# A change to a kernel

A Trainium2 kernel in Tile for eight cores. Each change is traced through the code before it is run; then its result is given, and at the end why.

## The inputs

From the reference program:

~~~python
D_MODEL = 1024
BATCH = 1
SEQ = 2048
DEPTH = 1
CHUNK = 64
D_MIX = D_MODEL
EPS = 1e-5
NEG = -1e30
F_FLOOR = 1e-6
A_DK = 128
A_DV = 128
A_WIDTH = D_MIX // 2
A_HEADS = A_WIDTH // A_DV
A_CHUNK = 16
POOL_WINDOWS = (2, 4, 8, 16)
B_GROUPS = 4
B_WIDTH = D_MIX // 4
B_GDIM = B_WIDTH // B_GROUPS
C_WIDTH = D_MIX - A_WIDTH - B_WIDTH
C_HEAD_DIM = 64
C_Q_HEADS = C_WIDTH // C_HEAD_DIM
C_KV_HEADS = 2
C_KV_WIDTH = C_KV_HEADS * C_HEAD_DIM
WINDOW = 128
N_PREV_CHUNKS = WINDOW // CHUNK - 1
D_IN = 3 * A_WIDTH + B_WIDTH + C_WIDTH + 2 * C_KV_WIDTH + D_MIX
ALPHA = (2.0 * DEPTH) ** 0.25
BETA = (8.0 * DEPTH) ** -0.25
kernel_name = 'hybrid_hgrn2_pool_swa_sink_deepnorm'
_drawn_inputs = setup_float32
def setup_float32(seed: int = 0) -> dict:
    key = jax.random.key(0)
    ks = jax.random.split(key, 12)
    f32 = jnp.float32
    x = jax.random.normal(ks[0], (BATCH, SEQ, D_MODEL), f32)
    w_in = jax.random.normal(ks[1], (DEPTH, D_MODEL, D_IN), f32) * D_MODEL ** -0.5
    b_in = 0.02 * jax.random.normal(ks[2], (DEPTH, D_IN), f32)
    lb_logits = 0.5 * jax.random.normal(ks[3], (DEPTH, A_WIDTH), f32)
    a_norm_gain = 1.0 + 0.05 * jax.random.normal(ks[4], (DEPTH, A_WIDTH), f32)
    pool_w = jax.random.normal(ks[5], (DEPTH, B_GROUPS, B_GDIM, B_GDIM), f32) * B_GDIM ** -0.5
    pool_scale = 1.0 + 0.05 * jax.random.normal(ks[6], (DEPTH, B_WIDTH), f32)
    attn_sinks = 0.5 * jax.random.normal(ks[7], (DEPTH, C_Q_HEADS), f32)
    w_out = jax.random.normal(ks[8], (DEPTH, D_MIX, D_MODEL), f32) * (D_MIX ** -0.5) * BETA
    b_out = 0.02 * jax.random.normal(ks[9], (DEPTH, D_MODEL), f32)
    ln_gain = 1.0 + 0.05 * jax.random.normal(ks[10], (DEPTH, D_MODEL), f32)
    ln_bias = 0.02 * jax.random.normal(ks[11], (DEPTH, D_MODEL), f32)
    return {'x': x, 'w_in': w_in, 'b_in': b_in, 'lb_logits': lb_logits,
            'a_norm_gain': a_norm_gain, 'pool_w': pool_w, 'pool_scale': pool_scale,
            'attn_sinks': attn_sinks, 'w_out': w_out, 'b_out': b_out,
            'ln_gain': ln_gain, 'ln_bias': ln_bias}
def setup_float32(seed=0):
    import zlib
    import numpy as np
    out = dict(_drawn_inputs(seed))
    spreads = {}
    factors = {'b_in': 6.34,
     'a_norm_gain': 5.684,
     'pool_scale': 8.0,
     'attn_sinks': 8.0,
     'b_out': 3.5,
     'ln_bias': 2.835}
    for name, (base, spread) in spreads.items():
        noise = np.random.default_rng([zlib.crc32(name.encode()), seed]).standard_normal(out[name].shape)
        drawn = base * np.exp(spread * noise) if base else spread * noise
        out[name] = __import__('jax').numpy.asarray(drawn.astype(out[name].dtype))
    for name, factor in factors.items():
        out[name] = (out[name] * factor).astype(out[name].dtype)
    return out
def setup_inputs():
    return {k: jnp.asarray(v).astype(jnp.bfloat16) for k, v in setup_float32(0).items()}
~~~

## The kernel

This version passes the check below. Lines that stand in the diff are not repeated here, as marked.

~~~python
from concourse import bass, mybir
from concourse.replica_groups import PhysicalAddress, get_dma_mask_from_physical, logical_to_physical_core_id
DT = mybir.dt
# ... lines 4 to 9 stand in the diff
HALO = 64
D = 1024
KT = D // 128
EPS = 1e-5
F_FLOOR = 1e-6
# ... lines 15 to 20 stand in the diff
    nc = tc.nc
    bf, f32, i32 = DT.bfloat16, DT.float32, DT.int32
    out = outs[0]
    x = ins["x"][0]
    w_in = ins["w_in"][0].rearrange("(k p) e -> p k e", p=128)
    b_in = ins["b_in"]
# ... lines 27 to 33 stand in the diff
            return cp.tile(shape, dtype, name=name)
        xn = sb([128, 2, D], bf, "xn")
# ... lines 36 to 103 stand in the diff
        xm = sb([128, 32], f32, "xm")
        V.tensor_tensor(xo[:], si[:], ti[:], op=ALU.bitwise_xor)
        V.tensor_tensor(gt[:], ti[:], si[:], op=ALU.is_gt)
        V.tensor_tensor(xm[:], xo[:], gt[:], op=ALU.mult)
        deq = sb([128, 32], f32, "deq")
        V.tensor_single_scalar(deq[:], xo[:], 0.0, op=ALU.is_equal)
# ... lines 110 to 117 stand in the diff
        V.tensor_scalar(mr[:], rk[:], pidf[:], None, op0=ALU.is_lt)
        omr = sb([128, 8], f32, "omr")
        V.tensor_scalar(omr[:], mr[:], -1.0, 1.0, op0=ALU.mult, op1=ALU.add)
# ... lines 121 to 313 stand in the diff
            for c in range(4):
                T.matmul(
                    ps[:, c, :],
                    lhsT=qcT[kv * 64:(kv + 1) * 64, c, :, :],
                    rhs=kcT[kv * 64:(kv + 1) * 64, c * 64:c * 64 + 128],
                    start=True, stop=True,
                )
            V.tensor_scalar(ps[:, 0, 0:64], ps[:, 0, 0:64], negm0[:], None, op0=ALU.add)
            sps.append(ps)
        mx = sb([128, 2, 4], f32, "mx")
# ... lines 324 to 348 stand in the diff
                for g in range(2):
                    T.matmul(
                        oc[g * 64:(g + 1) * 64, kv, c * 64:(c + 1) * 64],
                        lhsT=vc[:, c, kv * 64:(kv + 1) * 64],
# ... lines 353 to 440 stand in the diff
                if rank == 0:
                    cc.wait_entry_barrier(synchronizes=[yall])
                    total = sum(
                        bin(get_dma_mask_from_physical(logical_to_physical_core_id(arm.logical + r, arm.node_id_4), me)).count("1")
                        for r in range(1, NCORE)
# ... lines 446 to 458 stand in the diff
~~~

## The check

Each version is built for the chip and then run in the instruction-level simulator with its race detector on. The run must end, and the outputs must be finite and agree with the reference within bounds. A version can fail by a data race, a semaphore race, a deadlock, NaN or inf, wrong values, a read of memory that it has not written, or a refusal by the build. The simulator fills memory that was never written with NaN and refuses most reads of bytes that still belong to an earlier tile. Tile gives a tile its slot at its first write; tiles of one tag take their slots in the order in which the code first writes them, while other ready work may be reordered; a deadlock over slots is found when the kernel is built. The race detector takes semaphore waits and drains, with what follows from them, as order. Queue order serves between TensorE's matmuls and transposes, except in the row-tile case below; on another engine it does not order a compute instruction's write after an earlier compute instruction's read, whatever the distance. It also counts as data races, when nothing orders them, two engines on one PSUM bank and 32-partition quadrant, reads included; two matmuls from different row tiles of one tiling mode into one bank and quadrant; and two Pool instructions in which different Q7 cores both read or both write the same 16 partitions, the cores being counted from each operand's start partition. A wait on an engine's compute instruction covers its earlier compute instructions. Most reads of SBUF or PSUM bytes last written under another tensor's name are refused, padding included.

## Change 1, to the kernel above

~~~diff
--- before.py
+++ after.py
@@ -4,6 +4,7 @@
 ALU = mybir.AluOpType
 ACTF = mybir.ActivationFunctionType
 AX = mybir.AxisListType
+ET = mybir.EngineType
 NCORE = 8
 SEQ = 2048
 TOK = SEQ // NCORE
@@ -15,6 +16,7 @@
 NEG = -1e30
 ALPHA = 2.0 ** 0.25
 OFF_Q, OFF_F, OFF_I, OFF_U, OFF_QC, OFF_KC, OFF_VC, OFF_Z = 0, 512, 1024, 1536, 1792, 2048, 2176, 2304
+R_Q, R_F, R_I, R_U, R_KC, R_VC, R_Z, R_GAIN, R_PS, R_BOUT, R_QC, NROW = 0, 4, 8, 12, 16, 17, 18, 26, 30, 32, 40, 42
 def input_shard_spec():
     return {}
 def kernel(tc, ins, outs):
@@ -27,7 +29,11 @@
     w_out = ins["w_out"][0].rearrange("(k p) e -> p k e", p=128)
     V, S, G, T, Y = nc.vector, nc.scalar, nc.gpsimd, nc.tensor, nc.sync
     pid = nc.partition_id()
-    with tc.sbuf_pool(name="c", bufs=1) as cp, tc.sbuf_pool(name="r", bufs=2) as rp, tc.psum_pool(name="ps", bufs=8) as pp:
+    with (
+        tc.sbuf_pool(name="c", bufs=1) as cp,
+        tc.psum_pool(name="ps", bufs=8) as pp,
+        tc.manual_schedule(engines={ET.PE, ET.Activation, ET.DVE, ET.Pool, ET.SP}),
+    ):
         def bank(shape, dtype=f32):
             return pp.tile(shape, dtype, name="bank")
         def sb(shape, dtype, name):
@@ -36,68 +42,85 @@
         xh = sb([HALO, D], bf, "xh")
         w = sb([128, KT, 3328], bf, "w")
         wo = sb([128, KT, D], bf, "wo")
-        Y.dma_start(out=xn[:], in_=x[bass.ds(pid * TOK, TOK), :].rearrange("(t p) d -> p t d", p=128))
-        Y.dma_start(out=xh[:], in_=x[bass.ds((pid * TOK + (SEQ - HALO)) % SEQ, HALO), :])
+        vrow = sb([NROW, 128], bf, "vrow")
+        sinks = sb([128, 2], bf, "sinks")
+        pw = sb([128, 2, 128], bf, "pw")
+        lng = sb([128, D], bf, "lng")
+        lnb = sb([128, D], bf, "lnb")
+        LV = (1, 2, 4, 8, 16, 32, 64)
+        KQ = sb([128, 16, 1024], bf, "KQ")
+        kk, qq = KQ[:, 0, :], KQ[:, 1, :]
+        Kl = {1: kk, **{2 * h: KQ[:, 2 + i, :] for i, h in enumerate(LV)}}
+        Ql = {h: KQ[:, 9 + i, :] for i, h in enumerate(LV)}
+        q128 = sb([128, 1024], bf, "q128")
+        Ql[128] = q128[:]
+        yall = KQ[:].rearrange("p a b -> p (a b)")[:, 0:7 * 2 * D].rearrange("p (r t d) -> p r t d", r=7, t=2)
+        fT = sb([128, 2048], f32, "fT")
+        Tl, off = {}, 0
+        for h in (1, *(2 * h for h in LV)):
+            Tl[h] = fT[:, off:off + 1024 // h]
+            off += 1024 // h
+        diag = fT[:].bitcast(bf)[:, 0:28 * 128].rearrange("p (i m) -> p i m", m=128)
+        for tt in range(2):
+            Y.dma_start(out=xn[:, tt, :], in_=x[bass.ds(pid * TOK + tt * 128, 128), :])
         def load_w(a, b):
             Y.dma_start(out=w[:, :, a:b], in_=w_in[:, :, a:b])
         load_w(OFF_F, OFF_F + 256)
         load_w(OFF_F + 256, OFF_F + 512)
-        load_w(OFF_Q, OFF_Q + 512)
-        load_w(OFF_U, OFF_QC)
+        Y.dma_start(out=xh[:], in_=x[bass.ds((pid * TOK + (SEQ - HALO)) % SEQ, HALO), :])
+        rows = lambda v: v.rearrange("(a b) -> a b", b=128)
+        S.dma_start(out=vrow[0:26, :], in_=rows(b_in[0, :]))
+        S.dma_start(out=vrow[R_GAIN:R_GAIN + 4, :], in_=rows(ins["a_norm_gain"][0, :]))
+        S.dma_start(out=vrow[R_PS:R_PS + 2, :], in_=rows(ins["pool_scale"][0, :]))
+        S.dma_start(out=vrow[R_BOUT:R_BOUT + 8, :], in_=rows(ins["b_out"][0, :]))
+        S.dma_start(
+            out=vrow[R_QC:R_QC + 2, :].rearrange("g (k d) -> g k d", k=2),
+            in_=b_in[0, OFF_QC:OFF_QC + 256].rearrange("(k g d) -> g k d", k=2, g=2),
+        )
+        load_w(OFF_I, OFF_I + 256)
+        load_w(OFF_I + 256, OFF_I + 512)
+        load_w(OFF_Q, OFF_Q + 256)
+        load_w(OFF_Q + 256, OFF_Q + 512)
+        load_w(OFF_KC, OFF_Z)
         for g in range(2):
             for kv in range(2):
                 d0, s0 = OFF_QC + g * 128 + kv * 64, OFF_QC + kv * 128 + g * 64
                 Y.dma_start(out=w[:, :, d0:d0 + 64], in_=w_in[:, :, s0:s0 + 64])
-        load_w(OFF_KC, OFF_Z)
-        load_w(OFF_I, OFF_I + 512)
-        load_w(OFF_Z, OFF_Z + 512)
-        load_w(OFF_Z + 512, OFF_Z + 1024)
-        Y.dma_start(out=wo[:, 0:4, :], in_=w_out[:, 0:4, :])
-        Y.dma_start(out=wo[:, 4:8, :], in_=w_out[:, 4:8, :])
-        NV = 27
-        vrow = sb([NV, 128], bf, "vrow")
-        G.dma_start(out=vrow[0:4, :], in_=b_in[0, OFF_F:OFF_F + 512].rearrange("(a b) -> a b", b=128))
-        G.dma_start(out=vrow[4:8, :], in_=b_in[0, OFF_Q:OFF_Q + 512].rearrange("(a b) -> a b", b=128))
-        G.dma_start(out=vrow[8:10, :], in_=b_in[0, OFF_U:OFF_U + 256].rearrange("(a b) -> a b", b=128))
-        G.dma_start(
-            out=vrow[10:12, :].rearrange("g (k d) -> g k d", k=2),
-            in_=b_in[0, OFF_QC:OFF_QC + 256].rearrange("(k g d) -> g k d", k=2, g=2),
-        )
-        G.dma_start(out=vrow[12:13, :], in_=b_in[0, OFF_KC:OFF_KC + 128].rearrange("(a b) -> a b", b=128))
-        G.dma_start(out=vrow[13:21, :], in_=b_in[0, OFF_Z:OFF_Z + 1024].rearrange("(a b) -> a b", b=128))
-        G.dma_start(out=vrow[21:25, :], in_=ins["a_norm_gain"][0, :].rearrange("(a b) -> a b", b=128))
-        G.dma_start(out=vrow[25:27, :], in_=ins["pool_scale"][0, :].rearrange("(a b) -> a b", b=128))
-        sinks = sb([128, 2], bf, "sinks")
         for g in range(2):
-            G.dma_start(
+            Y.dma_start(
                 out=sinks[g * 64:(g + 1) * 64, :],
                 in_=ins["attn_sinks"][0, :].rearrange("(k g) -> g k", g=2)[g].partition_broadcast(64),
             )
-        pw = sb([128, 2, 128], bf, "pw")
-        V.memset(pw[:], 0.0)
-        for g in range(4):
-            r = (g % 2) * 64
-            G.dma_start(out=pw[r:r + 64, g // 2, r:r + 64], in_=ins["pool_w"][0, g])
-        bia = sb([128, 512], bf, "bia")
-        G.dma_start(out=bia[:], in_=b_in[0, OFF_I:OFF_I + 512].partition_broadcast(128))
-        bvc = sb([128, 128], bf, "bvc")
-        G.dma_start(out=bvc[:], in_=b_in[0, OFF_VC:OFF_VC + 128].partition_broadcast(128))
-        bout = sb([128, D], bf, "bout")
-        G.dma_start(out=bout[:], in_=ins["b_out"][0, :].partition_broadcast(128))
-        lng = sb([128, D], bf, "lng")
-        G.dma_start(out=lng[:], in_=ins["ln_gain"][0, :].partition_broadcast(128))
-        lnb = sb([128, D], bf, "lnb")
-        G.dma_start(out=lnb[:], in_=ins["ln_bias"][0, :].partition_broadcast(128))
+        load_w(OFF_U, OFF_QC)
+        for i in range(4):
+            load_w(OFF_Z + i * 256, OFF_Z + (i + 1) * 256)
+        SC = sb([128, 8, 128], bf, "SC")
+        V.memset(SC[:].bitcast(f32), 0.0)
         ident = sb([128, 128], bf, "ident")
         G.memset(ident[:], 0.0)
         G.affine_select(
             out=ident[:], in_=ident[:], compare_op=ALU.not_equal, fill=1.0, base=0,
             pattern=[[-1, 128]], channel_multiplier=1,
         )
+        G.memset(pw[:], 0.0)
+        for half in range(2):
+            r = half * 64
+            Y.dma_start(
+                out=pw[r:r + 64, :, r:r + 64],
+                in_=ins["pool_w"][0].rearrange("(t h) i o -> h i t o", h=2)[half],
+            )
         si = sb([128, 32], i32, "si")
         ti = sb([128, 32], i32, "ti")
+        rk = sb([128, 8], f32, "rk")
+        tpos = sb([128, 16], f32, "tpos")
+        iw = sb([128, 2], f32, "iw")
         G.iota(si[:], pattern=[[0, 32]], base=0, channel_multiplier=1)
         G.iota(ti[:], pattern=[[1, 32]], base=0, channel_multiplier=0)
+        G.iota(rk[:], pattern=[[1, 8]], base=0, channel_multiplier=0, allow_small_or_imprecise_dtypes=True)
+        G.iota(tpos[:], pattern=[[1, 16]], base=1, channel_multiplier=0, allow_small_or_imprecise_dtypes=True)
+        for g, win in enumerate((2, 4, 8, 16)):
+            r = (g % 2) * 64
+            G.memset(iw[r:r + 64, g // 2:g // 2 + 1], 1.0 / win)
         V.tensor_single_scalar(si[:], si[:], 31, op=ALU.bitwise_and)
         xo = sb([128, 32], i32, "xo")
         gt = sb([128, 32], f32, "gt")
@@ -110,8 +133,6 @@
         masks = sb([128, 5, 32], DT.uint8, "masks")
         for j in range(5):
             V.tensor_single_scalar(masks[:, j, :], xm[:], float(2 ** j), op=ALU.is_ge)
-        rk = sb([128, 8], f32, "rk")
-        G.iota(rk[:], pattern=[[1, 8]], base=0, channel_multiplier=0, allow_small_or_imprecise_dtypes=True)
         pidf = sb([128, 1], f32, "pidf")
         V.tensor_copy(pidf[:], rk[:, bass.ds(pid, 1)])
         mr = sb([128, 8], f32, "mr")
@@ -121,193 +142,146 @@
         has_prev = mr[:, 0:1]
         negm0 = sb([128, 1], f32, "negm0")
         V.tensor_scalar(negm0[:], omr[:, 0:1], NEG, None, op0=ALU.mult)
-        iw = sb([128, 2], f32, "iw")
-        for g, win in enumerate((2, 4, 8, 16)):
-            r = (g % 2) * 64
-            G.memset(iw[r:r + 64, g // 2:g // 2 + 1], 1.0 / win)
-        tpos = sb([128, 16], f32, "tpos")
-        G.iota(tpos[:], pattern=[[1, 16]], base=1, channel_multiplier=0, allow_small_or_imprecise_dtypes=True)
         rc = sb([128, 2, 16], f32, "rc")
         for tl in range(2):
             V.tensor_copy(rc[:, tl, :], tpos[:])
         V.reciprocal(rc[:], rc[:])
+        riw = sb([128, 2], f32, "riw")
+        V.reciprocal(riw[:], iw[:])
         for tl in range(2):
             V.tensor_scalar(rc[:, tl, :], rc[:, tl, :], omr[:, 0:1], iw[:, tl:tl + 1], op0=ALU.mult, op1=ALU.max)
-        lv = (1, 2, 4, 8, 16)
-        qL = {h: sb([128, 1024], bf, f"qL{h}") for h in lv}
-        kL = {h: sb([128, 1024], bf, f"kL{h}") for h in lv[1:]}
-        for t_ in list(qL.values()) + list(kL.values()):
-            nc.any.memset(t_[:], 0.0)
-        SC = sb([128, 8, 128], bf, "SC")
-        nc.any.memset(SC[:], 0.0)
+            V.tensor_scalar(rc[:, tl, :], rc[:, tl, :], riw[:, tl:tl + 1], None, op0=ALU.mult)
         xT = sb([128, KT, HALO + TOK], bf, "xT")
-        for tt in range(2):
+        def x_tile(tt):
             pt = bank([128, KT, 128], bf)
             for k in range(KT):
                 T.transpose(pt[:, k, :], xn[:, tt, k * 128:(k + 1) * 128], ident[:])
-            V.tensor_copy(xT[:, 0:4, HALO + tt * 128:HALO + (tt + 1) * 128], pt[:, 0:4, :])
-            S.copy(xT[:, 4:8, HALO + tt * 128:HALO + (tt + 1) * 128], pt[:, 4:8, :])
+            c0 = HALO + tt * 128
+            V.tensor_copy(xT[:, 0:4, c0:c0 + 128], pt[:, 0:4, :])
+            S.copy(xT[:, 4:8, c0:c0 + 128], pt[:, 4:8, :])
+        x_tile(0)
+        x_tile(1)
+        xTm = xT[:, :, HALO:HALO + TOK]
+        vb = sb([128, NROW], f32, "vb")
+        pt = bank([128, NROW], bf)
+        T.transpose(pt[:], vrow[:], ident[0:NROW, 0:NROW])
+        V.tensor_copy(vb[:], pt[:])
+        nvb = sb([128, 4], f32, "nvb")
+        V.tensor_scalar(nvb[:], vb[:, R_F:R_F + 4], -1.0, None, op0=ALU.mult)
+        def proj_T(col, dst_ps, rhs=None):
+            for k in range(KT):
+                T.matmul(dst_ps, lhsT=w[:, k, col:col + 128], rhs=(xTm if rhs is None else rhs)[:, k, :], start=(k == 0), stop=(k == KT - 1))
+        def bias_row(dst_ps, row, start=True):
+            T.matmul(dst_ps, lhsT=ident[0:NROW, row:row + 1].to_broadcast([NROW, 128]), rhs=vrow[:], start=start, stop=False)
+        def blk(v, h):
+            return v.rearrange("p (b s j) -> p b s j", s=2, j=h)
+        def tot(h):
+            return Tl[h].rearrange("p (b s) -> p b s", s=2)
+        def decay_level(dst, src, h, side, c0, c1, eng_mul, eng_copy):
+            n0, n1 = c0 // (2 * h), c1 // (2 * h)
+            a, b = blk(dst, h)[:, n0:n1], blk(src, h)[:, n0:n1]
+            t_ = tot(h)[:, n0:n1, 1 - side:2 - side]
+            eng_copy.tensor_copy(a[:, :, 1 - side, :], b[:, :, 1 - side, :])
+            eng_mul.tensor_tensor(a[:, :, side, :], b[:, :, side, :], t_.to_broadcast([128, n1 - n0, h]), op=ALU.mult)
+        for hv in range(2):
+            pss = []
+            for h in (2 * hv, 2 * hv + 1):
+                ps = bank([128, TOK])
+                proj_T(OFF_F + h * 128, ps[:])
+                S.activation(Tl[1][:, h * TOK:(h + 1) * TOK], ps[:], ACTF.Sigmoid, bias=vb[:, R_F + h:R_F + h + 1])
+                pss.append(ps)
+            for h in (2 * hv, 2 * hv + 1):
+                S.activation(kk[:, h * TOK:(h + 1) * TOK], pss[h % 2][:], ACTF.Sigmoid, bias=nvb[:, h:h + 1], scale=-1.0)
+            c0, c1 = hv * 512, (hv + 1) * 512
+            V.tensor_scalar(Tl[1][:, c0:c1], Tl[1][:, c0:c1], F_FLOOR, None, op0=ALU.max)
+            for h in LV:
+                n0, n1 = c0 // (2 * h), c1 // (2 * h)
+                V.tensor_tensor(Tl[2 * h][:, n0:n1], tot(h)[:, n0:n1, 0], tot(h)[:, n0:n1, 1], op=ALU.mult)
+            for h in LV:
+                decay_level(Kl[2 * h], Kl[h], h, 0, c0, c1, V, G)
+        F128 = sb([128, 8], f32, "F128")
+        V.tensor_copy(F128[:], Tl[128])
+        F2 = F128[:].rearrange("p (h t) -> p h t", t=2)
+        k128 = Kl[128]
+        va = sb([128, 2, 512], bf, "va")
+        for tt in range(2):
+            ps = bank([128, 512])
+            for j in range(4):
+                bias_row(ps[:, j * 128:(j + 1) * 128], R_I + j, start=(j == 0))
+            for k in range(KT):
+                T.matmul(ps[:], lhsT=xT[:, k, HALO + tt * 128:HALO + (tt + 1) * 128], rhs=w[:, k, OFF_I:OFF_I + 512], start=False, stop=(k == KT - 1))
+            S.copy(va[:, tt, :], ps[:])
         pt = bank([128, KT, HALO], bf)
         for k in range(KT):
             T.transpose(pt[:, k, :], xh[:, k * 128:(k + 1) * 128], ident[0:HALO, 0:HALO])
-        V.tensor_copy(xT[:, :, 0:HALO], pt[:])
-        xTm = xT[:, :, HALO:HALO + TOK]
-        vb = sb([128, NV], f32, "vb")
-        pt = bank([128, NV], bf)
-        T.transpose(pt[:], vrow[:], ident[0:NV, 0:NV])
-        V.tensor_copy(vb[:], pt[:])
-        nvb = sb([128, 4], f32, "nvb")
-        V.tensor_scalar(nvb[:], vb[:, 0:4], -1.0, None, op0=ALU.mult)
-        def proj_T(col, dst_ps, rhs=None, cols=None):
-            lhs = cols if cols is not None else (lambda k: w[:, k, col:col + 128])
-            for k in range(KT):
-                T.matmul(dst_ps, lhsT=lhs(k), rhs=(xTm if rhs is None else rhs)[:, k, :], start=(k == 0), stop=(k == KT - 1))
-        fP = sb([128, 1024], f32, "fP")
-        fS = sb([128, 1024], f32, "fS")
-        kk = sb([128, 1024], bf, "kk")
-        qq = sb([128, 1024], bf, "qq")
-        for h in range(4):
-            ps = bank([128, TOK])
-            proj_T(OFF_F + h * 128, ps[:])
-            S.activation(fP[:, h * TOK:(h + 1) * TOK], ps[:], ACTF.Sigmoid, bias=vb[:, h:h + 1])
-            S.activation(kk[:, h * TOK:(h + 1) * TOK], ps[:], ACTF.Sigmoid, bias=nvb[:, h:h + 1], scale=-1.0)
-        V.tensor_scalar(fP[:], fP[:], F_FLOOR, None, op0=ALU.max)
+        S.copy(xT[:, :, 0:HALO], pt[:])
         for h in range(4):
             ps = bank([128, TOK])
             proj_T(OFF_Q + h * 128, ps[:])
-            S.activation(qq[:, h * TOK:(h + 1) * TOK], ps[:], ACTF.Silu, bias=vb[:, 4 + h:5 + h])
-        def blk(t_, h):
-            return t_[:].rearrange("p (b s j) -> p b s j", s=2, j=h)
-        q32 = sb([128, 1024], bf, "q32")
-        k32 = sb([128, 1024], bf, "k32")
-        q64 = sb([128, 1024], bf, "q64")
-        k64 = sb([128, 1024], bf, "k64")
-        q128 = sb([128, 1024], bf, "q128")
-        k128 = sb([128, 1024], bf, "k128")
-        qL[32], kL[32], qL[64], kL[64] = q32, k32, q64, k64
-        F128 = sb([128, 8], f32, "F128")
-        h = 1
-        while h < 128:
-            P4, S4 = blk(fP, h), blk(fS, h)
-            nb = 1024 // (2 * h)
-            V.tensor_tensor(blk(qL[h], h)[:, :, 1, :], blk(qq, h)[:, :, 1, :], P4[:, :, 1, :], op=ALU.mult)
-            if h > 1:
-                V.tensor_tensor(blk(kL[h], h)[:, :, 0, :], blk(kk, h)[:, :, 0, :], S4[:, :, 0, :], op=ALU.mult)
-            right_tot = P4[:, :, 1, h - 1:h]
-            left_tot = P4[:, :, 0, h - 1:h]
-            if h == 1:
-                G.memset(S4[:, :, 1, :], 1.0)
-                G.tensor_copy(S4[:, :, 0, :], right_tot)
-                G.tensor_tensor(P4[:, :, 1, :], P4[:, :, 1, :], left_tot, op=ALU.mult)
-            else:
-                G.tensor_tensor(S4[:, :, 0, :], S4[:, :, 0, :], right_tot.to_broadcast([128, nb, h]), op=ALU.mult)
-                G.tensor_tensor(P4[:, :, 1, :], P4[:, :, 1, :], left_tot.to_broadcast([128, nb, h]), op=ALU.mult)
-            h *= 2
-        V.tensor_tensor(k128[:], kk[:], fS[:], op=ALU.mult)
-        V.tensor_tensor(q128[:], qq[:], fP[:], op=ALU.mult)
-        V.tensor_copy(F128[:], fP[:].rearrange("p (b j) -> p b j", j=128)[:, :, 127])
-        uT = sb([128, 2, HALO + TOK], f32, "uT")
-        for tl in range(2):
-            ps = bank([128, HALO + TOK])
-            proj_T(OFF_U + tl * 128, ps[:], rhs=xT)
-            S.activation(uT[:, tl, :], ps[:], ACTF.Identity, bias=vb[:, 8 + tl:9 + tl])
-        qcT = sb([128, 4, 2, 64], bf, "qcT")
-        for g in range(2):
-            ps = bank([128, TOK])
-            proj_T(OFF_QC + g * 128, ps[:])
-            S.activation(qcT[:, :, g, :], ps[:].rearrange("p (c t) -> p c t", c=4), ACTF.Identity, bias=vb[:, 10 + g:11 + g])
-        kcT = sb([128, HALO + TOK], bf, "kcT")
-        ps = bank([128, HALO + TOK])
-        proj_T(OFF_KC, ps[:], rhs=xT)
-        S.activation(kcT[:], ps[:], ACTF.Identity, bias=vb[:, 12:13])
-        vc = sb([128, 4, 128], bf, "vc")
-        ps = bank([128, 4, 128])
-        for c in range(4):
-            for k in range(KT):
-                T.matmul(ps[:, c, :], lhsT=xT[:, k, c * 64:c * 64 + 128], rhs=w[:, k, OFF_VC:OFF_VC + 128], start=(k == 0), stop=(k == KT - 1))
-        V.tensor_tensor(vc[:], ps[:], bvc[:].unsqueeze(1).to_broadcast([128, 4, 128]), op=ALU.add)
-        va = sb([128, 2, 512], bf, "va")
-        for tt in range(2):
-            ps = bank([128, 512])
-            for k in range(KT):
-                T.matmul(ps[:], lhsT=xT[:, k, HALO + tt * 128:HALO + (tt + 1) * 128], rhs=w[:, k, OFF_I:OFF_I + 512], start=(k == 0), stop=(k == KT - 1))
-            V.tensor_tensor(va[:, tt, :], ps[:], bia[:], op=ALU.add)
+            S.activation(qq[:, h * TOK:(h + 1) * TOK], ps[:], ACTF.Silu, bias=vb[:, R_Q + h:R_Q + h + 1])
         kn = sb([128, 8, 128], bf, "kn")
         pt = bank([128, 8, 128], bf)
         for i in range(8):
             T.transpose(pt[:, i, :], k128[:, i * 128:(i + 1) * 128], ident[:])
-        V.tensor_copy(kn[:], pt[:])
-        U = []
+        S.copy(kn[:, 0:4, :], pt[:, 0:4, :])
+        V.tensor_copy(kn[:, 4:8, :], pt[:, 4:8, :])
+        Ups = []
         for tt in range(2):
             ps = bank([128, 4, 128])
             for hd in range(4):
                 T.matmul(ps[:, hd, :], lhsT=kn[:, hd * 2 + tt, :], rhs=va[:, tt, hd * 128:(hd + 1) * 128], start=True, stop=True)
-            u_ = sb([128, 4, 128], f32, f"U{tt}")
-            V.tensor_copy(u_[:], ps[:])
-            U.append(u_)
+            Ups.append(ps)
+        U0 = sb([128, 4, 128], f32, "U0")
+        S.copy(U0[:], Ups[0][:])
         XW = 4 * 128 + 8
         mine = sb([128, XW], bf, "mine")
         every = sb([128, 8, XW], bf, "every")
-        F2 = F128[:].rearrange("p (h t) -> p h t", t=2)
         for hd in range(4):
             V.scalar_tensor_tensor(
-                mine[:, hd * 128:(hd + 1) * 128], U[0][:, hd, :], F2[:, hd, 1:2], U[1][:, hd, :], op0=ALU.mult, op1=ALU.add
+                mine[:, hd * 128:(hd + 1) * 128], U0[:, hd, :], F2[:, hd, 1:2], Ups[1][:, hd, :], op0=ALU.mult, op1=ALU.add
             )
         V.tensor_tensor(mine[:, 512:520].bitcast(f32), F2[:, :, 0], F2[:, :, 1], op=ALU.mult)
         with tc.collective(replica_groups=[list(range(8))], shared_outs=[every[:]], sems=1) as cc:
             (recv,) = cc.sems
             inc = cc.remote_dma_broadcast_einops(every[:], mine[:], remote_sem=recv, repeat="R p f -> S p R f")
             cc.wait_inc(recv, inc, acquire=[every[:]])
-        PSL = {}
-        for a, b in ((0, 1), (2, 4), (8, 16)):
-            ps = bank([128, 2, 8, 32])
-            for i, hh in enumerate((a, b)):
-                ql = qq if hh == 0 else qL[hh]
-                kl = kk if hh <= 1 else kL[hh]
-                for th in range(8):
-                    for g in range(4):
-                        o = th * 128 + g * 32
-                        T.matmul(ps[g * 32:(g + 1) * 32, i, th, :], lhsT=kl[:, o:o + 32], rhs=ql[:, o:o + 32], start=True, stop=True, tile_position=(0, g * 32))
-                PSL[hh] = ps[:, i, :, :]
-        sc = sb([128, 8, 32], bf, "sc")
-        V.tensor_tensor(sc[:], PSL[0], deq[:].unsqueeze(1).to_broadcast([128, 8, 32]), op=ALU.mult)
-        for j, hh in enumerate(lv):
-            V.copy_predicated(sc[:], masks[:, j, :].unsqueeze(1).to_broadcast([128, 8, 32]), PSL[hh])
-        for g in range(4):
-            nc.any.tensor_copy(SC[g * 32:(g + 1) * 32, :, g * 32:(g + 1) * 32], sc[g * 32:(g + 1) * 32, :, :])
-        ps = bank([128, 8, 32])
-        for th in range(8):
-            for b in range(2):
-                o = th * 128 + b * 64
-                T.matmul(ps[b * 64:b * 64 + 32, th, :], lhsT=k32[:, o:o + 32], rhs=q32[:, o + 32:o + 64], start=True, stop=True, tile_position=(0, b * 64))
-        for b in range(2):
-            S.copy(SC[b * 64:b * 64 + 32, :, b * 64 + 32:b * 64 + 64], ps[b * 64:b * 64 + 32, :, :])
-        ps = bank([64, 8, 64])
-        for th in range(8):
-            o = th * 128
-            T.matmul(ps[:, th, :], lhsT=k64[:, o:o + 64], rhs=q64[:, o + 64:o + 128], start=True, stop=True)
-        S.copy(SC[0:64, :, 64:128], ps[:])
-        Dall = every[:, :, 512:520].bitcast(f32)
-        c_ = sb([128, 8, 4], f32, "c_")
-        run = sb([128, 9, 4], f32, "run")
-        V.memset(run[:], 1.0)
-        for r in range(6, -1, -1):
-            V.tensor_scalar(c_[:, r, :], run[:, r + 1, :], mr[:, r:r + 1], None, op0=ALU.mult)
-            if r > 0:
-                tmp = rp.tile([128, 4], f32, name="dtmp")
-                V.tensor_scalar(tmp[:], Dall[:, r, :], mr[:, r:r + 1], omr[:, r:r + 1], op0=ALU.mult, op1=ALU.add)
-                V.tensor_tensor(run[:, r, :], run[:, r + 1, :], tmp[:], op=ALU.mult)
-        S0 = sb([128, 4, 128], f32, "S0")
-        for hd in range(4):
-            V.tensor_scalar(S0[:, hd, :], every[:, 0, hd * 128:(hd + 1) * 128], c_[:, 0, hd:hd + 1], None, op0=ALU.mult)
-            for r in range(1, 7):
-                V.scalar_tensor_tensor(
-                    S0[:, hd, :], every[:, r, hd * 128:(hd + 1) * 128], c_[:, r, hd:hd + 1], S0[:, hd, :], op0=ALU.mult, op1=ALU.add
-                )
-        Sb = sb([128, 2, 4, 128], bf, "Sb")
-        V.tensor_copy(Sb[:, 0, :, :], S0[:])
-        for hd in range(4):
-            V.scalar_tensor_tensor(Sb[:, 1, hd, :], S0[:, hd, :], F2[:, hd, 0:1], U[0][:, hd, :], op0=ALU.mult, op1=ALU.add)
+            sent = cc.last_trigger
+        after_send = []
+        for k in (4, 6, 0, 2):
+            after_send.append(Y.dma_start(out=wo[:, k:k + 2, :], in_=w_out[:, k:k + 2, :]))
+        Y.dma_start(out=lng[:], in_=ins["ln_gain"][0, :].partition_broadcast(128))
+        Y.dma_start(out=lnb[:], in_=ins["ln_bias"][0, :].partition_broadcast(128))
+        tc.add_manual_dep(
+            after_send[0].ins, sent.ins.name, mybir.DependencyInfo(mybir.DependencyClass.Sync, mybir.DependencyReason.DATA),
+            reason="the state exchange goes ahead of the last weights",
+        )
+        V.tensor_tensor(Ql[1], qq, Tl[1], op=ALU.mult)
+        for h in LV:
+            decay_level(Ql[2 * h], Ql[h], h, 1, 0, 1024, V, G)
+        kcT = sb([128, HALO + TOK], bf, "kcT")
+        ps = bank([128, HALO + TOK])
+        proj_T(OFF_KC, ps[:], rhs=xT)
+        S.activation(kcT[:], ps[:], ACTF.Identity, bias=vb[:, R_KC:R_KC + 1])
+        vc = sb([128, 4, 128], bf, "vc")
+        ps = bank([128, 4, 128])
+        for c in range(4):
+            bias_row(ps[:, c, :], R_VC)
+            for k in range(KT):
+                T.matmul(ps[:, c, :], lhsT=xT[:, k, c * 64:c * 64 + 128], rhs=w[:, k, OFF_VC:OFF_VC + 128], start=False, stop=(k == KT - 1))
+        S.copy(vc[:], ps[:])
+        qcT = sb([128, 4, 2, 64], bf, "qcT")
+        for g in range(2):
+            ps = bank([128, TOK])
+            proj_T(OFF_QC + g * 128, ps[:])
+            S.activation(qcT[:, :, g, :], ps[:].rearrange("p (c t) -> p c t", c=4), ACTF.Identity, bias=vb[:, R_QC + g:R_QC + g + 1])
+        W = 16 + TOK
+        uT = sb([128, 2, W], f32, "uT")
+        ub = sb([128, 2, TOK], bf, "ub")
+        for tl in range(2):
+            ps = bank([128, W])
+            proj_T(OFF_U + tl * 128, ps[:], rhs=xT[:, :, HALO - 16:HALO + TOK])
+            S.activation(uT[:, tl, :], ps[:], ACTF.Identity, bias=vb[:, R_U + tl:R_U + tl + 1])
+            S.activation(ub[:, tl, :], ps[:, 16:W], ACTF.Identity, bias=vb[:, R_U + tl:R_U + tl + 1])
         sps = []
         for kv in range(2):
             ps = bank([128, 4, 128])
@@ -324,25 +298,116 @@
         ngm = sb([128, 2, 4], f32, "ngm")
         sink32 = sb([128, 2], f32, "sink32")
         V.tensor_copy(sink32[:], sinks[:])
+        sink8 = sink32[:].unsqueeze(2).to_broadcast([128, 2, 4])
         den = sb([128, 2, 4], f32, "den")
         esk = sb([128, 2, 4], f32, "esk")
         p = sb([128, 2, 4, 128], bf, "p")
         for kv in range(2):
             V.tensor_reduce(mx[:, kv, :], sps[kv][:], axis=AX.X, op=ALU.max)
-            V.tensor_scalar(mx[:, kv, :], mx[:, kv, :], 0.125, sink32[:, kv:kv + 1], op0=ALU.mult, op1=ALU.max)
-            V.tensor_scalar(ngm[:, kv, :], mx[:, kv, :], -1.0, None, op0=ALU.mult)
+        V.scalar_tensor_tensor(mx[:], mx[:], 0.125, sink8, op0=ALU.mult, op1=ALU.max)
+        V.tensor_scalar(ngm[:], mx[:], -1.0, None, op0=ALU.mult)
+        V.tensor_tensor(esk[:], sink8, mx[:], op=ALU.subtract)
+        for kv in range(2):
             for c in range(4):
                 S.activation(p[:, kv, c, :], sps[kv][:, c, :], ACTF.Exp, bias=ngm[:, kv, c:c + 1], scale=0.125, accum_out=den[:, kv, c:c + 1])
-            S.activation(esk[:, kv, :], ngm[:, kv, :], ACTF.Exp, bias=sink32[:, kv:kv + 1])
+        S.activation(esk[:], esk[:], ACTF.Exp)
         V.tensor_tensor(den[:], den[:], esk[:], op=ALU.add)
         V.reciprocal(den[:], den[:])
-        V.tensor_tensor(p[:], p[:], den[:].unsqueeze(3).to_broadcast([128, 2, 4, 128]), op=ALU.mult)
+        G.tensor_tensor(p[:], p[:], den[:].unsqueeze(3).to_broadcast([128, 2, 4, 128]), op=ALU.mult)
+        sA = sb([128, 2, W], f32, "sA")
+        sB = sb([128, 2, W], f32, "sB")
+        sw = sb([128, 2, TOK], bf, "sw")
+        npw = sb([128, 2, 128], bf, "npw")
+        pws = sb([128, 2, 128], bf, "pws")
+        G.tensor_scalar(uT[:, :, 0:16], uT[:, :, 0:16], has_prev, None, op0=ALU.mult)
+        G.tensor_tensor(sA[:, :, 2:W], uT[:, :, 2:W], uT[:, :, 1:W - 1], op=ALU.add)
+        G.tensor_tensor(sB[:, :, 4:W], sA[:, :, 4:W], sA[:, :, 2:W - 2], op=ALU.add)
+        G.tensor_tensor(sA[:, 1, 8:W], sB[:, 1, 8:W], sB[:, 1, 4:W - 4], op=ALU.add)
+        G.tensor_tensor(sB[64:128, 1, 16:W], sA[64:128, 1, 16:W], sA[64:128, 1, 8:W - 8], op=ALU.add)
+        for src, pr in ((sA, slice(0, 64)), (sB, slice(64, 128))):
+            V.tensor_tensor(src[pr, :, 16:32], src[pr, :, 16:32], rc[pr], op=ALU.mult)
+            V.tensor_copy(sw[pr], src[pr, :, 16:W])
+        V.tensor_scalar(npw[:], pw[:], -1.0, None, op0=ALU.mult)
+        for tl in range(2):
+            V.tensor_scalar(pws[:, tl, :], pw[:, tl, :], iw[:, tl:tl + 1], None, op0=ALU.mult)
+        zg = sb([128, 8, TOK], bf, "zg")
+        mixT = sb([128, 8, TOK], bf, "mixT")
+        def gate(e):
+            ps = bank([128, TOK])
+            proj_T(OFF_Z + e * 128, ps[:])
+            S.activation(zg[:, e, :], ps[:], ACTF.Silu, bias=vb[:, R_Z + e:R_Z + e + 1])
+            if e < 6:
+                V.tensor_scalar(zg[:, e, :], zg[:, e, :], vb[:, R_GAIN + e:R_GAIN + e + 1], None, op0=ALU.mult)
+        for e in (0, 1, 2, 3):
+            gate(e)
+        Dall = every[:, :, 512:520].bitcast(f32)
+        bc84 = lambda v: v.unsqueeze(2).to_broadcast([128, 8, 4])
+        run = [sb([128, 16, 4], f32, f"run{i}") for i in range(2)]
+        V.memset(run[0][:], 1.0)
+        V.memset(run[1][:], 1.0)
+        c_ = sb([128, 8, 4], f32, "c_")
+        a, b = run
+        V.tensor_tensor(a[:, 0:8, :], Dall, bc84(mr[:]), op=ALU.mult)
+        V.tensor_tensor(a[:, 0:8, :], a[:, 0:8, :], bc84(omr[:]), op=ALU.add)
+        for st in (1, 2, 4):
+            V.tensor_tensor(b[:, 0:8, :], a[:, 0:8, :], a[:, st:8 + st, :], op=ALU.mult)
+            a, b = b, a
+        V.tensor_tensor(c_[:], a[:, 1:9, :], bc84(mr[:]), op=ALU.mult)
+        for r in range(7):
+            for hd in range(4):
+                V.tensor_scalar(diag[:, r * 4 + hd, :], ident[:], c_[:, r, hd:hd + 1], None, op0=ALU.mult)
+        for e in (4, 5):
+            gate(e)
+        PSL = {}
+        for a, b in ((0, 1), (2, 4), (8, 16)):
+            ps = bank([128, 2, 8, 32])
+            for i, hh in enumerate((a, b)):
+                ql = qq if hh == 0 else Ql[hh]
+                kl = kk if hh == 0 else Kl[hh]
+                for th in range(8):
+                    for g in range(4):
+                        o = th * 128 + g * 32
+                        T.matmul(ps[g * 32:(g + 1) * 32, i, th, :], lhsT=kl[:, o:o + 32], rhs=ql[:, o:o + 32], start=True, stop=True, tile_position=(0, g * 32))
+                PSL[hh] = ps[:, i, :, :]
+        ps32 = bank([128, 8, 32])
+        for th in range(8):
+            for b in range(2):
+                o = th * 128 + b * 64
+                T.matmul(ps32[b * 64:b * 64 + 32, th, :], lhsT=Kl[32][:, o:o + 32], rhs=Ql[32][:, o + 32:o + 64], start=True, stop=True, tile_position=(0, b * 64))
+        ps64 = bank([64, 8, 64])
+        for th in range(8):
+            o = th * 128
+            T.matmul(ps64[:, th, :], lhsT=Kl[64][:, o:o + 64], rhs=Ql[64][:, o + 64:o + 128], start=True, stop=True)
+        sc = sb([128, 8, 32], bf, "sc")
+        V.tensor_tensor(sc[:], PSL[0], deq[:].unsqueeze(1).to_broadcast([128, 8, 32]), op=ALU.mult)
+        for j, hh in enumerate(LV[0:5]):
+            V.copy_predicated(sc[:], masks[:, j, :].unsqueeze(1).to_broadcast([128, 8, 32]), PSL[hh])
+        for g in range(4):
+            V.tensor_copy(SC[g * 32:(g + 1) * 32, :, g * 32:(g + 1) * 32], sc[g * 32:(g + 1) * 32, :, :])
+        for b in range(2):
+            S.copy(SC[b * 64:b * 64 + 32, :, b * 64 + 32:b * 64 + 64], ps32[b * 64:b * 64 + 32, :, :])
+        S.copy(SC[0:64, :, 64:128], ps64[:])
+        for e in (6, 7):
+            gate(e)
         pT = sb([128, 2, 4, 128], bf, "pT")
         pt = bank([128, 2, 4, 128], bf)
         for kv in range(2):
             for c in range(4):
                 T.transpose(pt[:, kv, c, :], p[:, kv, c, :], ident[:])
-        V.tensor_copy(pT[:], pt[:])
+        S.copy(pT[:], pt[:])
+        pb = bank([128, 2, TOK])
+        for tl in range(2):
+            T.matmul(pb[:, tl, :], lhsT=pws[:, tl, :], rhs=sw[:, tl, :], start=True, stop=False)
+            T.matmul(pb[:, tl, :], lhsT=npw[:, tl, :], rhs=ub[:, tl, :], start=False, stop=True)
+        V.tensor_tensor(mixT[:, 4:6, :], pb[:], zg[:, 4:6, :], op=ALU.mult)
+        S0 = bank([128, 4, 128])
+        for hd in range(4):
+            for r in range(7):
+                T.matmul(S0[:, hd, :], lhsT=diag[:, r * 4 + hd, :], rhs=every[:, r, hd * 128:(hd + 1) * 128], start=(r == 0), stop=(r == 6))
+        Sb = sb([128, 2, 4, 128], bf, "Sb")
+        S.copy(Sb[:, 0, :, :], S0[:])
+        for hd in range(4):
+            V.scalar_tensor_tensor(Sb[:, 1, hd, :], S0[:, hd, :], F2[:, hd, 0:1], U0[:, hd, :], op0=ALU.mult, op1=ALU.add)
         oc = bank([128, 2, TOK])
         for kv in range(2):
             for c in range(4):
@@ -353,88 +418,71 @@
                         rhs=pT[:, kv, c, g * 64:(g + 1) * 64],
                         start=True, stop=True, tile_position=(0, g * 64),
                     )
-        ocs = sb([128, 2, TOK], bf, "ocs")
-        S.copy(ocs[:], oc[:])
-        W = HALO + TOK
-        G.tensor_scalar(uT[:, :, 0:HALO], uT[:, :, 0:HALO], has_prev, None, op0=ALU.mult)
-        s2 = sb([128, 2, W], f32, "s2")
-        s4 = sb([128, 2, W], f32, "s4")
-        s8 = sb([128, W], f32, "s8")
-        A0 = HALO - 16
-        G.tensor_tensor(s2[:, :, A0 + 2:W], uT[:, :, A0 + 2:W], uT[:, :, A0 + 1:W - 1], op=ALU.add)
-        G.tensor_tensor(s4[:, :, A0 + 4:W], s2[:, :, A0 + 4:W], s2[:, :, A0 + 2:W - 2], op=ALU.add)
-        G.tensor_tensor(s8[:, A0 + 8:W], s4[:, 1, A0 + 8:W], s4[:, 1, A0 + 4:W - 4], op=ALU.add)
-        G.tensor_tensor(s2[64:128, 1, HALO:W], s8[64:128, HALO:W], s8[64:128, HALO - 8:W - 8], op=ALU.add)
-        pl = sb([128, 2, TOK], bf, "pl")
-        srcs = ((0, 0, s2[0:64, 0, HALO:W]), (1, 0, s4[64:128, 0, HALO:W]), (0, 1, s8[0:64, HALO:W]), (1, 1, s2[64:128, 1, HALO:W]))
-        for half, tl, src in srcs:
-            pr = slice(half * 64, half * 64 + 64)
-            V.scalar_tensor_tensor(pl[pr, tl, :], src, iw[pr, tl:tl + 1], uT[pr, tl, HALO:W], op0=ALU.mult, op1=ALU.subtract)
-            t16 = rp.tile([128, 16], f32, name="t16")
-            V.tensor_tensor(t16[pr, :], src[:, 0:16], rc[pr, tl, :], op=ALU.mult)
-            V.tensor_tensor(pl[pr, tl, 0:16], t16[pr, :], uT[pr, tl, HALO:HALO + 16], op=ALU.subtract)
-        pb = bank([128, 2, TOK])
-        for tl in range(2):
-            T.matmul(pb[:, tl, :], lhsT=pw[:, tl, :], rhs=pl[:, tl, :], start=True, stop=True)
-        pbs = sb([128, 2, TOK], bf, "pbs")
-        S.copy(pbs[:], pb[:])
-        zg = sb([128, 8, TOK], bf, "zg")
-        mixT = sb([128, 8, TOK], bf, "mixT")
-        for e in (4, 5, 6, 7, 0, 1, 2, 3):
-            ps = bank([128, TOK])
-            proj_T(OFF_Z + e * 128, ps[:])
-            S.activation(zg[:, e, :], ps[:], ACTF.Silu, bias=vb[:, 13 + e:14 + e])
-            if e < 6:
-                col = 21 + e if e < 4 else 25 + (e - 4)
-                G.tensor_scalar(zg[:, e, :], zg[:, e, :], vb[:, col:col + 1], None, op0=ALU.mult)
-        V.tensor_tensor(mixT[:, 4:6, :], pbs[:], zg[:, 4:6, :], op=ALU.mult)
-        V.tensor_tensor(mixT[:, 6:8, :], ocs[:], zg[:, 6:8, :], op=ALU.mult)
-        xr = sb([128, 2, D], f32, "xr")
-        for tt in range(2):
-            G.tensor_scalar(xr[:, tt, :], xn[:, tt, :], ALPHA, None, op0=ALU.mult)
-            G.tensor_tensor(xr[:, tt, :], xr[:, tt, :], bout[:], op=ALU.add)
+        V.tensor_tensor(mixT[:, 6:8, :], oc[:], zg[:, 6:8, :], op=ALU.mult)
         ysend = sb([128, 2, D], bf, "ysend")
-        yall = w[:].rearrange("p k e -> p (k e)")[:, 0:8 * 2 * D].rearrange("p (r t d) -> p r t d", r=8, t=2)
-        epst = sb([128, 1], f32, "epst")
-        V.memset(epst[:], EPS)
-        for tt in range(2):
+        ss = sb([128, 2, 4], f32, "ss")
+        on = sb([128, 2, 4, 128], bf, "on")
+        junk = sb([128, 128], bf, "junk")
+        def a_out(tt):
             po = bank([128, 4, 128])
             for hd in range(4):
                 th = hd * 2 + tt
                 T.matmul(po[:, hd, :], lhsT=SC[:, th, :], rhs=va[:, tt, hd * 128:(hd + 1) * 128], start=True, stop=False)
                 T.matmul(po[:, hd, :], lhsT=q128[:, th * 128:(th + 1) * 128], rhs=Sb[:, tt, hd, :], start=False, stop=True)
-            ss = rp.tile([128, 4], f32, name="ss")
-            junk = rp.tile([128, 128], bf, name="junk")
+            s_ = ss[:, tt, :]
             for hd in range(4):
-                S.activation(junk[:], po[:, hd, :], ACTF.Square, accum_out=ss[:, hd:hd + 1])
-            S.activation(ss[:], ss[:], ACTF.Sqrt, bias=epst[:], scale=1.0 / 128)
-            V.reciprocal(ss[:], ss[:])
-            on = rp.tile([128, 4, 128], bf, name="on")
-            V.tensor_tensor(on[:], po[:], ss[:].unsqueeze(2).to_broadcast([128, 4, 128]), op=ALU.mult)
+                S.activation(junk[:], po[:, hd, :], ACTF.Square, scale=128.0 ** -0.5, accum_out=ss[:, tt, hd:hd + 1])
+            G.tensor_scalar(s_, s_, EPS, -0.5, op0=ALU.add, op1=ALU.pow)
+            V.tensor_tensor(on[:, tt], po[:], s_.unsqueeze(2).to_broadcast([128, 4, 128]), op=ALU.mult)
+        def a_mix(tt):
             pt = bank([128, 4, 128], bf)
             for hd in range(4):
-                T.transpose(pt[:, hd, :], on[:, hd, :], ident[:])
+                T.transpose(pt[:, hd, :], on[:, tt, hd, :], ident[:])
             V.tensor_tensor(mixT[:, 0:4, tt * 128:(tt + 1) * 128], pt[:], zg[:, 0:4, tt * 128:(tt + 1) * 128], op=ALU.mult)
-            yr = rp.tile([128, 2, 512], f32, name="yr")
-            st = rp.tile([128, 2, 6], f32, name="st")
+        yr = sb([128, 2, 2, 512], f32, "yr")
+        st = sb([128, 2, 2, 6], f32, "st")
+        mv = sb([128, 2, 2], f32, "mv")
+        rstd = sb([128, 2, 2], f32, "rstd")
+        py = {}
+        def out_bc(tt):
             for hf in range(2):
-                py = bank([128, 512])
-                for i, e in enumerate((4, 5, 6, 7, 0, 1, 2, 3)):
-                    T.matmul(py[:], lhsT=mixT[:, e, tt * 128:(tt + 1) * 128], rhs=wo[:, e, hf * 512:(hf + 1) * 512], start=(i == 0), stop=(i == 7))
-                V.tensor_tensor(yr[:, hf, :], py[:], xr[:, tt, hf * 512:(hf + 1) * 512], op=ALU.add)
-                V.bn_stats(st[:, hf, :], yr[:, hf, :])
-            mv = rp.tile([128, 2], f32, name="mv")
-            V.bn_aggr(mv[:], st[:])
-            rstd = rp.tile([128, 1], f32, name="rstd")
-            S.activation(rstd[:], mv[:, 1:2], ACTF.Sqrt, bias=epst[:])
-            V.reciprocal(rstd[:], rstd[:])
-            yn = ysend[:, tt, :]
-            V.tensor_scalar(yn, yr[:].rearrange("p a b -> p (a b)"), mv[:, 0:1], rstd[:], op0=ALU.subtract, op1=ALU.mult)
-            V.tensor_tensor(yn, yn, lng[:], op=ALU.mult)
-            V.tensor_tensor(yn, yn, lnb[:], op=ALU.add)
+                ps = bank([128, 512])
+                for j in range(4):
+                    bias_row(ps[:, j * 128:(j + 1) * 128], R_BOUT + hf * 4 + j, start=(j == 0))
+                for e in (4, 5, 6, 7):
+                    T.matmul(ps[:], lhsT=mixT[:, e, tt * 128:(tt + 1) * 128], rhs=wo[:, e, hf * 512:(hf + 1) * 512], start=False, stop=False)
+                py[tt, hf] = ps
+        def out_a(tt):
+            for hf in range(2):
+                ps = py[tt, hf]
+                for e in range(4):
+                    T.matmul(ps[:], lhsT=mixT[:, e, tt * 128:(tt + 1) * 128], rhs=wo[:, e, hf * 512:(hf + 1) * 512], start=False, stop=(e == 3))
+                V.scalar_tensor_tensor(yr[:, tt, hf, :], xn[:, tt, hf * 512:(hf + 1) * 512], ALPHA, ps[:], op0=ALU.mult, op1=ALU.add)
+                V.bn_stats(st[:, tt, hf, :], yr[:, tt, hf, :])
+        def norm(tt):
+            V.bn_aggr(mv[:, tt, :], st[:, tt])
+            rs, nm = rstd[:, tt, 0:1], rstd[:, tt, 1:2]
+            G.tensor_scalar(rs, mv[:, tt, 1:2], EPS, -0.5, op0=ALU.add, op1=ALU.pow)
+            V.scalar_tensor_tensor(nm, mv[:, tt, 0:1], -1.0, rs, op0=ALU.mult, op1=ALU.mult)
+            S.activation(ysend[:, tt, 512:1024], yr[:, tt, 1, :], ACTF.Identity, bias=nm, scale=rs)
+            V.tensor_scalar(ysend[:, tt, 0:512], yr[:, tt, 0, :], mv[:, tt, 0:1], rs, op0=ALU.subtract, op1=ALU.mult)
+            for hf in range(2):
+                yn = ysend[:, tt, hf * 512:(hf + 1) * 512]
+                V.tensor_tensor(yn, yn, lng[:, hf * 512:(hf + 1) * 512], op=ALU.mult)
+                V.tensor_tensor(yn, yn, lnb[:, hf * 512:(hf + 1) * 512], op=ALU.add)
+        a_out(0)
+        a_out(1)
+        out_bc(0)
+        a_mix(0)
+        out_a(0)
+        out_bc(1)
+        a_mix(1)
+        norm(0)
+        out_a(1)
+        norm(1)
         ov = out[0].rearrange("(r t p) d -> p r t d", p=128, t=2)
         with tc.collective(replica_groups=[list(range(8))], shared_outs=[yall], sems=2) as cc:
-            for arm in tc.SwitchCoreId([mybir.EngineType.Pool]):
+            for arm in tc.SwitchCoreId([ET.Pool]):
                 rank = arm.logical % 8
                 me = int(arm) % 128
                 dst = logical_to_physical_core_id(arm.logical - rank, arm.node_id_4)
@@ -446,13 +494,12 @@
                     )
                     for tt in range(2):
                         G.dma_start(out=ov[:, 0, tt, :], in_=ysend[:, tt, :])
-                    for tt in range(2):
-                        cc.wait_inc(cc.sems[tt], total, acquire=[yall[:, 1:8, tt, :]])
-                        G.dma_start(out=ov[:, 1:8, tt, :], in_=yall[:, 1:8, tt, :])
+                        cc.wait_inc(cc.sems[tt], total, acquire=[yall[:, :, tt, :]])
+                        G.dma_start(out=ov[:, 1:8, tt, :], in_=yall[:, :, tt, :])
                 else:
                     pa = PhysicalAddress.from_phys(dst, node_id=arm.node_id_4)
                     for tt in range(2):
                         cc.remote_dma(
-                            yall[:, rank, tt, :], ysend[:, tt, :], remote_sem=cc.sems[tt], pid=pa.pnc, routing_id=pa.rid,
+                            yall[:, rank - 1, tt, :], ysend[:, tt, :], remote_sem=cc.sems[tt], pid=pa.pnc, routing_id=pa.rid,
                             dma_engine_mask=get_dma_mask_from_physical(me, dst),
                         )
~~~

### Trace

1. Hunks in order.
 - Imports gain `ET`; a row table `R_*` with `NROW = 42`.
 - Pools: `rp` goes; `tc.manual_schedule` covers all five engines.
 - `KQ` (16 x 1024 bf16) holds the K and Q levels, and `yall` views it; `fT` holds the totals, and `diag` views it.
 - Loads are reordered; `vrow` is 42 rows, filled from S.
 - Constants are regrouped; `rc` becomes a ratio.
 - The decay is a chain of copy and multiply; K runs before the exchange, Q after it.
 - Biases enter by `bias_row` matmuls; attention, pooling, gates and carry are recast; `S0` is a PSUM sum.
 - The tail is split into `a_out`, `a_mix`, `out_bc`, `out_a`, `norm`.
 - The final gather uses 7 slots of `KQ`.

2. Is every `vrow` row written and at the right index? `vrow[0:26]` takes 3328/128 = 26 rows; then 26:30, 30:32, 32:40 and 40:42. That gives 42. OFF_F/128 = 4, OFF_I/128 = 8, OFF_U/128 = 12, OFF_KC/128 = 16, OFF_VC/128 = 17, OFF_Z/128 = 18, all equal to the table. Gate e=4 reads column 30, which is R_PS.

3. `bias_row`: lhsT is column `row` of `ident[0:42]` broadcast to 128, and rhs is `vrow[:]`, so each output partition receives row `row`. For `va`, j=0 has start=True over columns 0:128. The Trainium skill's PSUM page says such a matmul clears the bits of the whole 2 KiB bank on the written quadrants. So j=1..3 with start=False find clear bits and overwrite, and the k loop then adds. In `vc` each c starts anew after c-1 is finished, and clearing bits leaves the data. Every operand starts at partition 0, so no second row tile of one mode meets the bank. Correct sums.

4. `Tl`: 1024+512+256+128+64+32+16+8 = 2040 of 2048 columns. For hv=1, h=64: n0 = 512/128 = 4, n1 = 8, writing `Tl[128][:, 4:8]`. Both halves exist before `V.tensor_copy(F128[:], Tl[128])`.

5. K levels: at side 0, G copies the right half and V multiplies the left half by the right total. First, h=1: `Kl[2]` is left*f(right). Last, h=64: `Kl[128]` decays to the end of the 128 block. Both halves of each block are written, so nothing is unwritten. Q levels: `Ql[1] = qq*Tl[1]`; side 1 multiplies the right half by the left total, which is the inclusive prefix product. `Kl[hh]` with `Ql[hh]` then covers a right block against its left neighbour. KQ rows: 0, 1, then 2..8 for Kl[2..128], then 9..15 for Ql[1..64]; `Ql[128]` is `q128`. No row is shared.

6. Left blocks of Q were formerly zero and now are not. Do they leak? The masks demand t>s and xor >= 2^j, and later j overwrite, so the survivor has its top bit at j, a right query against a left key. For t<s `PSL[0]*deq` yields finite zero. The 32 and 64 blocks slice right queries explicitly. No leak.

7. `diag` overlays `fT`: 28*128 = 3584 of 4096 bf16. Its V writes follow the Q chain's `tot(h)` reads in code order, within one tile, so Tile has a tracked WAR; `F128` was copied out already. `diag` is written as bf16 and read as bf16, under the same tile. The carry itself: `run` starts at ones, and steps 1, 2, 4 read up to index 11 of 16; `a[:, 1:9]` gives the suffix product after r, with r=7 reading the one at index 8. This equals the removed recurrence. Rounding c to bf16 costs about 2^-9 relative, beside operands already bf16.

8. Pooling: W = 272. `sA[2:]`, `sB[4:]`, `sA[:,1,8:]`, `sB[64:128,1,16:]`; column 16 of the last needs `sA` 16 and 8, both written. Partitions 0:64 of `sA` hold windows 2 and 8; 64:128 of `sB` hold 4 and 16, matching `iw`. On rank 0, rc = max(1/t, 1/win)*win; elsewhere 1. `pws` brings in 1/win and `npw` subtracts u. Values agree.

9. Pool instructions on partitions 64:128 run from core 0. The `sB[64:128]` add reads what the `sA[:,1]` add wrote, a tracked RAW, and that wait covers the earlier reads by other cores. The next Pool work, the `pow` on `ss`, follows through V's `sw` read, SC, T and S. The `iw[64:128]` memsets come after full-width iotas to other tiles; the addresses differ, and the K copies later wait through `riw`, `vb` and `kk`. One point stays thin: no printed line shows a wait between `tpos` and the second `iw` memset, though they share no bytes.

10. Does manual order deadlock over eight banks? `pss` lives 2, `Ups` 2, `sps` 2. The most at once is three `PSL` banks plus `ps32` and `ps64`, 5, all read before `gate(6)`. At the tail: po0, po1, py00, py01, pt is 5; py10, py11 and another pt come after out_a(0)'s readers. For every tile the readers stand in code before the eighth later tile's first write, so T waits only on earlier code. No cycle.

11. Exchange: `mine` is sent after K, and every core sends before `cc.wait_inc`. Pool's Q copies come after it, and no send depends on them. The manual dependency ties the `wo` DMA to the trigger; that DMA is not needed by the send, so neither direction closes a loop.

12. `yall` over `KQ`: 7*2*1024 = 14336 of 16384. A peer's write could meet rank 0's PSL matmuls reading `KQ`; `shared_outs=[yall]` names exactly that view. Ranks 1..7 write slots 0..6, and `ov[:, 1:8]` takes all seven. Each tt waits its own semaphore for `total` before its DMA.

13. Legality: `mine` takes `Ups[1]` from PSUM with `U0` in SBUF; `Sb[:,1]` takes S0 from PSUM and U0 from SBUF; `yr` takes ps and `xn`; each VectorE instruction has one PSUM tensor. G touches only SBUF (`p`, `ss`, `mv`, `uT`). Square scale 128^-0.5 makes `ss` the mean, and `pow` -0.5 gives the reciprocal root; the Trainium skill does not say whether Pool takes `pow`. S and V both read `pt`, `kn`'s bank and `S0`; Tile serialises a same-bank pair of two engines within a tensor.

14. Attention: mx = max(0.125*mx, sink), esk = exp(sink - mx), and den adds it before the reciprocal. Same softmax. Space: w 53248, KQ 32768, wo 16384 and the rest total about 170 KB, well below 208 KiB.

15. Weighing: no certain fault was found. Residual risks are the partition-64 Pool memsets, Pool `pow`, and bf16 rounding through seven levels. The riskiest new access is the remote write into `KQ`, a view that `shared_outs=[yall]` names. The forecast is a pass.

Verdict before the run: it passes the check (chance of passing: 77 in 100).

### Result

The version was refused by the build.

~~~text
AssertionError: tensor_scalar on nc.gpsimd: op0=add and op1=pow must each be one of bypass, add, subtract, mult, max, min, is_equal, is_gt, is_ge, is_le, is_lt, the Pool engine's TENSOR_SCALAR op set (neuron-cc: NCC_IXCG966 "Instruction engine check failed (Pool)"; a bit-vector op pair is a Vector-engine-only form there, NCC_IBIR766). not_equal and the bit-vector ops run on nc.vector.tensor_scalar; divide, pow, mod and abs_max on neither engine's tensor_scalar
~~~

## Trying a fix

The build refuses a `tensor_scalar` on `nc.gpsimd` whose pair is op0=add and op1=pow. Its last clause adds that `pow` is accepted on neither engine's `tensor_scalar`, so changing `G` to `V` would not help. Two added lines have this pair: `G.tensor_scalar(s_, s_, EPS, -0.5, ...)` in `a_out`, the first in call order, and `G.tensor_scalar(rs, mv[:, tt, 1:2], EPS, -0.5, ...)` in `norm`. Steps 13 and 15 left Pool `pow` open and did not find the refusal. A repair must give (v + EPS) to the power -0.5 without `pow` in a `tensor_scalar`. The change removed exactly that: a `Sqrt` activation with `bias=epst[:]`, followed by `V.reciprocal`. Both places get it back, with `epst` set beside `ysend`. The scale 1/128 stays out, because the new `Square` scale already makes `ss` the mean.

~~~diff
--- before.py
+++ after.py
@@ -421,4 +421,6 @@
         V.tensor_tensor(mixT[:, 6:8, :], oc[:], zg[:, 6:8, :], op=ALU.mult)
         ysend = sb([128, 2, D], bf, "ysend")
+        epst = sb([128, 1], f32, "epst")
+        V.memset(epst[:], EPS)
         ss = sb([128, 2, 4], f32, "ss")
         on = sb([128, 2, 4, 128], bf, "on")
@@ -433,5 +435,6 @@
             for hd in range(4):
                 S.activation(junk[:], po[:, hd, :], ACTF.Square, scale=128.0 ** -0.5, accum_out=ss[:, tt, hd:hd + 1])
-            G.tensor_scalar(s_, s_, EPS, -0.5, op0=ALU.add, op1=ALU.pow)
+            S.activation(s_, s_, ACTF.Sqrt, bias=epst[:])
+            V.reciprocal(s_, s_)
             V.tensor_tensor(on[:, tt], po[:], s_.unsqueeze(2).to_broadcast([128, 4, 128]), op=ALU.mult)
         def a_mix(tt):
@@ -463,5 +466,6 @@
             V.bn_aggr(mv[:, tt, :], st[:, tt])
             rs, nm = rstd[:, tt, 0:1], rstd[:, tt, 1:2]
-            G.tensor_scalar(rs, mv[:, tt, 1:2], EPS, -0.5, op0=ALU.add, op1=ALU.pow)
+            S.activation(rs, mv[:, tt, 1:2], ACTF.Sqrt, bias=epst[:])
+            V.reciprocal(rs, rs)
             V.scalar_tensor_tensor(nm, mv[:, tt, 0:1], -1.0, rs, op0=ALU.mult, op1=ALU.mult)
             S.activation(ysend[:, tt, 512:1024], yr[:, tt, 1, :], ACTF.Identity, bias=nm, scale=rs)
~~~

No printed line uses `pow` any more, and the new calls are forms the passing kernel used. `epst` holds four bytes per partition before padding. In code order each `Sqrt` waits only on earlier work, so the manual schedule gains no cycle, and no PSUM operand is added. The refusal came during the build, so a race, a Pool partition-64 conflict or a wrong value elsewhere in this large change may still show. A pass is somewhat more likely than not. Chance of passing: 66 in 100.

The patched version passed the check.

The run confirms that with `pow` gone from both sites the build accepts the version and the check passes; the patched version was not run on a chip. The patch cures the fault and keeps the rest of the change. It gives up the single Pool instruction: the reciprocal root takes a `Sqrt` on S and a `V.reciprocal` again. The two sites were mended together, so neither was tested alone.

## Why change 1 failed

The deciding rule comes from the build's message: both ops of a Pool `tensor_scalar` have to be in that engine's set, so one legal op does not carry the other. Before the change these two values needed no such instruction: ScalarE took the root and VectorE the reciprocal.

On a chip. The build refuses this version, so no program exists and nothing reaches a chip.

The trace in hindsight. Step 13 reached the place and let it go. It said "`pow` -0.5 gives the reciprocal root", checked the arithmetic and the memory, and left the legality of the op open. Step 15 then listed "Pool `pow`" as a residual risk and still forecast a pass. The op and engine pair was new at two sites, and nothing in the passing code vouched for it.

Step 9 is right that the `pow` on `ss` in `a_out(0)` is the next Pool work in code after the window sums. V's `sw` copies wait for the sums, V's `SC` copies come after those, the `po` matmuls read `SC`, and S squares `po` into `ss`. Its remarks that the addresses of the `iw` memsets and the iotas differ, and that `tpos` and `iw` share no bytes, settle nothing: the check goes by the 16 partitions that two different cores both read or both write, not by bytes. Step 10 does not name `pb`, `S0` and `oc`, but each is read in code before the next bank is first written, so its 5 stands; the patched version keeps that bank order. Step 14 puts the space too low: the tiles add up to about 190 KB per partition (186 KiB), not 170 KB, which is still below 208 KiB.

To carry over. When a change moves a reciprocal root from ScalarE and VectorE to a fused `tensor_scalar` on Pool, check each of its two ops against what that engine's instruction accepts. An op with no support there should weigh as a likely build refusal, not a footnote.
